# Hybrid transformer stack with latent, recurrent, differential and stick-breaking mixing, plus FFNs

A Trainium2 kernel in raw Bass, and a series of changes to it. Each change is traced through the code, then its result is given.

The kernel carries 256 tokens through a chain of sublayers, with the 2048 features laid out as 16 blocks on the partitions. The SyncEngine streams weight tiles through a ring of 4 slots, PE multiplies them into two alternating `acc` pairs, and the Vector engine evacuates the results, often into the tiles `S[0]` and `S[1]`. ScalarE computes exponentials, roots and splits, turns PSUM results into SBUF tiles, and in the last FFN issues the output DMAs from `ob[0]` and `ob[1]`. Every hand-over is ordered by a named semaphore, in most cases with a running count that a `Tally` keeps, and the Vector engine waits on its own increments through `own` where it reuses its own data. Python loops unroll short sequences, while `T.turns` wraps repeated bodies as hardware loops with a fixed count per turn.

## The inputs

The reference program's inputs, by name, type and shape:

~~~text
x: float32 [1, 256, 2048]
c: float32 [1, 2048]
positions: int32 [1, 256]
w_ada: float32 [1, 2048, 6144]
b_ada: float32 [1, 6144]
w_in: float32 [1, 2048, 4160]
conv_w: float32 [1, 4, 1024]
conv_b: float32 [1, 1024]
w_rg_a: float32 [1, 16, 64, 64]
b_rg_a: float32 [1, 1024]
w_rg_x: float32 [1, 16, 64, 64]
b_rg_x: float32 [1, 1024]
lru_lambda: float32 [1, 1024]
q_a_norm: float32 [1, 512]
w_uq: float32 [1, 512, 1536]
kv_a_norm: float32 [1, 512]
w_ukv: float32 [1, 512, 2048]
q_norm_nope: float32 [1, 128]
q_norm_rope: float32 [1, 64]
k_norm_nope: float32 [1, 128]
k_norm_rope: float32 [1, 64]
w_out: float32 [1, 2048, 2048]
positions_2: int32 [1, 256]
attn_norm_g_2: float32 [2, 2048]
ffn_norm_g_2: float32 [2, 2048]
a_w_qkv_2: float32 [1, 2048, 6144]
a_q_norm_g_2: float32 [1, 128]
a_k_norm_g_2: float32 [1, 128]
a_lambda_q1_2: float32 [1, 128]
a_lambda_k1_2: float32 [1, 128]
a_lambda_q2_2: float32 [1, 128]
a_lambda_k2_2: float32 [1, 128]
a_subln_g_2: float32 [1, 256]
a_w_o_2: float32 [1, 2048, 2048]
kv_norm_g_2: float32 [2048]
b_w_kv_2: float32 [2048, 4096]
b_w_q_2: float32 [1, 2048, 2048]
b_w_o_2: float32 [1, 2048, 2048]
ffn_w_up_2: float32 [2, 2048, 11264]
ffn_conv_w_2: float32 [2, 3, 5632]
ffn_conv_b_2: float32 [2, 5632]
ffn_w_down_2: float32 [2, 5632, 2048]
~~~

## The kernel

This version passes the check below. Parts that the changes do not touch are left out, as marked.

~~~python
from contextlib import ExitStack, contextmanager
import numpy as np
import concourse.bass as bass
from concourse import mybir
F32 = mybir.dt.float32
F32R = mybir.dt.float32r
BF16 = mybir.dt.bfloat16
I32 = mybir.dt.int32
ALU = mybir.AluOpType
ACT = mybir.ActivationFunctionType
AX_X = mybir.AxisListType.X
P = 128
TOK = 256
D = 2048
KT = D // P
D_RNN = 1024
LORA = 512
LT = LORA // P
HEADS = 8
NOPE = 128
ROPE = 64
V_DIM = 128
A_HEADS = 8
B_HEADS = 16
HD = 128
ROT = HD // 4
D_FF = 5632
FT = D_FF // P
GROUP = FT // 2
EPS = 1e-6
LRU_C = 8.0
LAMBDA_INIT = 0.2
SM1 = float(NOPE + ROPE) ** -0.5
SM2 = float(HD) ** -0.5
MASKED = -1e30
TWO_PI = 2 * float(np.pi)
TWO_PI_PARTS = [6.28125, 253 * 2.0 ** -17, 85 * 2.0 ** -24]
TWO_PI_PARTS.append(TWO_PI - sum(TWO_PI_PARTS))
PI_BELOW, HALF_PI = 3.1415925, float(np.pi) / 2
ROUND = 1.5 * 2 ** 23
UK = 4
RING = 4
ADA_COLS = 1024
GATE_COLS = 512
XR, GR, QC, KVC, KR, GA = 0, 1024, 2048, 2560, 3072, 3136
VEC_ROWS = [("c", 16), ("b_ada", 48), ("conv_w", 32), ("conv_b", 8), ("b_rg_a", 8), ("b_rg_x", 8),
# ... lines 47 to 51 left out
VEC = {}
# ... lines 53 to 56 left out
VEC_CONV_W = 2 * P
VEC_CONV_B = VEC_CONV_W + 2 * 3 * FT
VEC_END = VEC_CONV_B + 2 * FT
PACKS = -(-VEC_END // P)
PACK_ROWS = [P, _at - P, P, P, VEC_END - 4 * P]
C_IDENT, C_ONES64, C_TURN, C_TURN_A, C_TRI, C_CAUSAL, C_CHUNK, C_CAP, C_STRICT, C_COLS = range(10)
def constants():
# ... lines 64 to 83 left out
    out[:, 9 * P] = np.tile(inv1, P // len(inv1))
    out[:, 9 * P + 1] = np.tile(inv2, P // len(inv2))
    return out
class Tally:
    def __init__(self, sem):
        self.sem, self.n, self.turn, self.per = sem, 0, None, 0
    def now(self):
        return self.n if self.turn is None else self.turn * self.per + self.n
    def next(self, k=1):
        self.n += k
        return self.sem, self.now()
    def one(self):
        self.n += 1
        return self.sem, 1
SEMAPHORES = [
# ... lines 99 to 138 left out
HEAD_STEPS = ([("q", 0, 4), ("q", 1, 4), ("kv", 0, 4), ("kv", 1, 4), ("kr", 0, 2)]
              + [("nope", g, 1) for g in range(4)] + [("rope", g, 1) for g in range(2)]
              + [("knope", g, 1) for g in range(4)] + [("v", g, 1) for g in range(4)])
N_VECTORS = len(VEC_ROWS) + 2 + 3 + 1
RES_STAGES = 4
UNIT = 64
UNITS = 32 + 48 + 32 + 96 + 32 + 2 * (2 * 88 + 2 * 48) + 96 + 32
# ... lines 146 to 167 left out
def program(nc, t, out, consts):
    ctx = ExitStack()
    with ctx:
        sems = [ctx.enter_context(nc.semaphore(n)) for n in SEMAPHORES]
        sems += [ctx.enter_context(nc.semaphore(f"raw_in{s}")) for s in range(RING)]
        def sb(name, shape, dt=F32):
            return ctx.enter_context(nc.sbuf_tensor(name, [P, *shape], dt))
# ... lines 175 to 189 left out
        S = [sb(f"S{e}", [2, TOK]) for e in range(2)]
# ... lines 191 to 194 left out
        YS = GROUP * 2 * TOK * 4
        ARENA = 32 * 1024
        slab = ctx.enter_context(nc.sbuf_tensor("slab", [P, YS + ARENA], mybir.dt.uint8))
# ... lines 198 to 202 left out
            def __init__(self, prefix, start):
                self.prefix, self.at = prefix, start
            def __call__(self, name, shape, dt=F32):
                n = 4 if dt != BF16 else 2
                where = self.at
                self.at += -(-n * int(np.prod(shape)) // 32) * 32
                assert self.at <= base + YS + ARENA, (self.prefix, name, self.at - base)
                return nc.alloc_sbuf_tensor_at(self.prefix + name, [P, *shape], dt, offset=where)
# ... lines 211 to 234 left out
        LB = [o(f"L{e}", [3 * P]) for e in range(2)]
        AB = [o(f"A{e}", [3 * P]) for e in range(2)]
# ... lines 237 to 239 left out
        UG = [o(f"ug{e}", [2, 2 + TOK]) for e in range(2)]
# ... lines 241 to 243 left out
        acc = [ctx.enter_context(nc.psum_tensor(f"acc{b}", [P, 2, 512], F32)) for b in range(2)]
        sums = ctx.enter_context(nc.psum_tensor("sums", [P, 512], F32))
        scores = ctx.enter_context(nc.psum_tensor("scores", [P, 512], F32))
        turned = ctx.enter_context(nc.psum_tensor("turned", [P, 512], F32))
        mixed = ctx.enter_context(nc.psum_tensor("mixed", [P, 512], F32))
        def const(n, rows=P, cols=P):
            return cst[0:rows, n * P:n * P + cols]
        ident = const(C_IDENT)
        def col(name, k=0):
            at = VEC[name] + k
            return vcol[:, at:at + 1]
        def both(tile):
            return tile[:, :].unsqueeze(1).to_broadcast([P, 2, TOK])
        def two(bank):
            return bank[:, :].rearrange("p (a b) -> p a b", a=2)
        def flat(tile):
            return tile.rearrange("p a b -> p (a b)")
        block = ctx.enter_context(nc.Block())
        @block.sync
        def _(sp):
            T = Tallies(sems)
# ... lines 265 to 274 left out
            def tiles(w, row, cols, rows=UK):
                return w[row:row + rows * P, cols].rearrange("(k p) n -> p k n", p=P)
            def whole(slot):
                return slot.rearrange("p (k n) -> p k n", k=UK)
            def pair(w, cols, blocks=KT, row=0):
                for k in range(0, blocks, UK):
                    n = min(UK, blocks - k)
                    load((lambda slot, n=n: slot[:, 0:n * 256].rearrange("p (k n) -> p k n", k=n),
                          tiles(w, row + k * P, cols, n)))
# ... lines 284 to 326 left out
            def output_product(w, row=0, blocks=KT):
                per = 2 * -(-blocks // UK)
                with T.turns(sp, 4, lo_ready=per) as i:
                    for e in range(2):
                        pair(w, bass.ds(i * 512 + e * 256, 256), blocks, row)
# ... lines 332 to 356 left out
        def _(pool):
            T = Tallies(sems)
# ... lines 359 to 364 left out
        def _(pe):
            T = Tallies(sems)
            units, pairs = [0], [0]
            def pair(right, blocks=KT, before=None, after=None, acc_wait=True, tokens_out=False):
                a = acc[pairs[0] % 2]
                if pairs[0] >= 2:
# ... lines 371 to 394 left out
            def feature_sums(src, weights, out, first=True, last=True):
                for e in range(2):
                    mm = pe.matmul(out, weights, src[:, e, :], start=first and e == 0, stop=last and e == 1)
                return mm
# ... lines 399 to 421 left out
            pe.wait_ge(*T.cols_ready.next())
            pe.matmul(mixed[:, 0:2], ones[:, :], small[:, 0:2], start=True, stop=True).then_inc(T.mixed_ready.sem, 1)
            pe.wait_ge(T.ada_used.sem, 6 + 96)
            pe.wait_ge(*T.mixed_read.next())
# ... lines 426 to 428 left out
            def normed(k):
                if k % 2 == 0:
                    pe.wait_ge(*T.lo_out.next())
            def sums_bank():
                pe.wait_ge(*T.sums_read.next())
# ... lines 434 to 448 left out
            def rope_turn(step):
                what, g, _ = step
                if what in ("q", "kv", "v"):
                    return
                pe.wait_ge(*T.heads_out.next())
                if what in ("kr", "rope"):
                    pe.wait_ge(*T.mixed_read.next())
# ... lines 456 to 492 left out
            def scores_bank():
                if not first_scores[0]:
                    pe.wait_ge(*T.scores_read.next())
                first_scores[0] = False
# ... lines 497 to 506 left out
            def turn_weights(w):
                pe.wait_ge(*T.weights_ready.next())
                pe.wait_ge(*T.turned_read.next())
                for k in range(3):
                    mm = pe.transpose(turned[:, k * P:k * P + P], w[:, k * P:k * P + P], ident)
                mm.then_inc(T.turned_ready.sem, 1)
            def weigh(e, value, wT):
                at = e * TOK
                pe.matmul(mixed[:, at:at + TOK], value(0), wT[:, 0:TOK], start=True, stop=False)
                return pe.matmul(mixed[:, at + P:at + TOK], value(1), wT[:, TOK:TOK + P], start=False, stop=True)
# ... lines 517 to 535 left out
                def in_recurrent(n):
                    if n < 2:
                        latent_scores(2 * it + n)
                    if n == 3:
                        turn_weights(p1[0])
# ... lines 541 to 550 left out
            def residual_product(blocks=KT, squares=True, stored=False, tiles=2):
                T.lo_out.n += blocks // tiles
                ready = T.lo_out.n
                def gated(k):
                    if k in (0, blocks - 2):
                        pe.wait_ge(T.lo_out.sem, ready - (0 if k else 2 // tiles))
                def square_sums(p, first, last):
                    pe.wait_ge(*T.sq_ready.next())
                    if first:
                        sums_bank()
                    feature_sums(sq[p % 2], ones[:, :], sums[:, 0:TOK], first, last).then_inc(T.sums_ready.sem, 1)
                def turn_out(e):
                    pe.wait_ge(*T.res_ready.next())
                    pe.wait_ge(*T.turned_read.next())
                    for j in range(2):
                        for m in range(2):
                            at = m * TOK + j * P
                            mm = pe.transpose(turned[:, at:at + P], fin[e][:, j, m * P:m * P + P], ident)
                    mm.then_inc(T.turned_ready.sem, 1)
                def two_pairs(first):
                    for e in range(2):
                        def after(n):
                            if n == 1 and not (first and e == 0):
                                if squares:
                                    square_sums(1 - e, first and e == 1, False)
                                if stored:
                                    turn_out(1 - e)
                        pair(lambda k: ys[:, k, :], blocks, before=gated if e == 0 else None, after=after)
                per = dict(acc_read=2, lo_ready=2 * -(-blocks // UK))
                if stored:
                    T.res_ready.n = RES_STAGES * KT // 2
                if squares or stored:
                    two_pairs(True)
                    per.update(dict(sq_ready=2) if squares else dict(res_ready=2, turned_read=2))
                with T.turns(pe, 3 if squares or stored else 4, **per):
                    two_pairs(False)
                if squares:
                    square_sums(1, False, True)
                if stored:
                    turn_out(1)
            residual_product()
            def diff_scores(c):
                if c == 0:
                    pe.wait_ge(*T.heads_out.next())
                scores_bank()
                for m in range(2):
                    at, w = m * P, P * (m + 1)
                    pe.matmul(scores[:, at:at + w], qA[:, c, m * P:m * P + P], kA[:, c, 0:w], start=True, stop=False)
                    mm = pe.matmul(scores[:, at + w - P:at + w], identb[:, :], chunkb[:, :], start=False, stop=True)
                mm.then_inc(T.scores_ready.sem, 1)
            def diff_sums(n):
                pe.wait_ge(*T.sq_ready.next())
                sums_bank()
                pe.matmul(sums[:, :], ones[:, :], flat(sq[n][:, :, :]), start=True, stop=True).then_inc(T.sums_ready.sem, 1)
            def diff_turn(src, k):
                pe.wait_ge(*T.heads_out.next(1 + k))
                pe.wait_ge(*T.mixed_read.next())
                pe.matmul(mixed[:, :], const(C_TURN_A), flat(src[:, :, :]), start=True, stop=True)\
                    .then_inc(T.mixed_ready.sem, 1)
            def diff_out():
                pe.wait_ge(*T.mixed_read.next())
                pe.wait_ge(T.turned_read.sem, T.turned_read.now() + 1)
                for d in range(2):
                    mm = weigh(d, lambda m: vA[:, m, d * P:d * P + P], wTA)
                mm.then_inc(T.mixed_ready.sem, 1)
            def diff_out_sums():
                pe.wait_ge(*T.sq_ready.next())
                sums_bank()
                feature_sums(sq[0], ones[:, :], sums[:, 0:TOK]).then_inc(T.sums_ready.sem, 1)
            def two_heads(first):
                for e in range(2):
                    live = not (first and e == 0)
                    def in_q(n):
                        if live and n in (0, 2):
                            diff_scores(n // 2)
                    def in_k(n):
                        if n == 0:
                            diff_sums(0)
                        if live and n == 1:
                            turn_weights(wA)
                        if n == 3:
                            diff_turn(qA, 0)
                    def in_v(n):
# ... lines 634 to 639 left out
                        if n == 3:
                            diff_turn(kA, 1)
                    pair(lambda k: xs[:, k, :], before=None if live else normed, after=in_q)
                    pair(lambda k: xs[:, k, :], after=in_k)
                    pair(lambda k: xs[:, k, :], after=in_v, tokens_out=True)
            two_heads(True)
            with T.turns(pe, A_HEADS // 2 - 1, lo_ready=24, acc_read=6, heads_out=8, scores_read=4, sq_ready=6,
                         sums_read=6, mixed_read=6, weights_ready=2, turned_read=2):
                two_heads(False)
# ... lines 649 to 654 left out
            def ffn(last):
                ready = T.lo_out.n
                T.lo_out.n += KT // 2
                def normed_by(k):
                    if k % 2 == 0:
                        pe.wait_ge(T.lo_out.sem, ready + k // 2 + 1)
                for g in range(2):
                    with T.turns(pe, GROUP // 2, lo_ready=2 * UK, acc_read=2):
                        for e in range(2):
                            pair(lambda k: xs[:, k, :], before=normed_by if (g, e) == (0, 0) else None)
                    residual_product(GROUP, squares=g == 1 and not last, stored=g == 1 and last, tiles=1)
            ffn(False)
            ready = T.lo_out.n
            T.lo_out.n += KT // 2
            def normed_by(k):
                if k % 2 == 0:
                    pe.wait_ge(T.lo_out.sem, ready + k // 2 + 1)
            for part in range(2):
                with T.turns(pe, B_HEADS // 4, lo_ready=8, acc_read=2):
                    for e in range(2):
                        pair(lambda k: xs[:, k, :], before=normed_by if (part, e) == (0, 0) else None,
                             tokens_out=part == 1)
            def stick_scores():
                pe.wait_ge(*T.heads_out.next())
                scores_bank()
                pe.wait_ge(*T.turned_read.next())
# ... lines 681 to 692 left out
            def stick_out():
                pe.wait_ge(*T.probs_out.next(2))
                pe.wait_ge(*T.mixed_read.next())
                for e in range(2):
                    mm = weigh(e, lambda m: vcur[:, m, e * HD:e * HD + HD], AB[e])
                mm.then_inc(T.mixed_ready.sem, 1)
            def stick(n):
                if n == 0:
                    stick_scores()
                if n in (1, 2):
                    stick_sums(n - 1)
                if n == 3:
                    stick_out()
            def two_query_pairs(first):
                for e in range(2):
                    live = not (first and e == 0)
                    pair(lambda k: xs[:, k, :], before=None if live else normed, after=stick if live else None)
# ... lines 710 to 718 left out
        def _(act):
            T = Tallies(sems)
# ... lines 721 to 733 left out
            def hi_to(unit):
                hi(unit - hi_count[0])
            def split(to):
                act.wait_ge(*T.split_me.next())
                f(to[0], to[1], ACT.Copy).then_inc(T.hi_out.sem, 1)
            def root(width, n):
                act.wait_ge(*T.sums_ready.next())
                r = flat(rs[:, :, :])[:, 0:width]
                f(r, sums[:, 0:width], ACT.Ln, scale=1.0 / n, bias=epsc[:, 0:1]).then_inc(*T.sums_read.one())
                act.wait_ge(T.sums_read.sem, T.sums_read.now())
                f(r, r, ACT.Exp, scale=-0.5).then_inc(T.rs_ready.sem, 1)
            def norm_splits():
                for g in range(KT // 2):
                    split((xs[:, 2 * g:2 * g + 2, 0:TOK], tmp[g % 2][:, :, :]))
# ... lines 748 to 754 left out
            act.wait_ge(T.turned_read.sem, T.turned_read.now())
            f(small[:, 8:24], vcol[:, VEC["c"]:VEC["c"] + KT], ACT.Silu).then_inc(T.for_dve.sem, 1)
            for g in range(KT // 2):
                act.wait_ge(*T.turned_ready.next())
                if g >= 2:
                    act.wait_ge(*T.sums_ready.next())
                f(flat(sq[g % 2][:, :, :]), turned[:, :], ACT.Square).then_inc(T.sq_ready.sem, 1)
                f(flat(h[:, 2 * g:2 * g + 2, :]), turned[:, :], ACT.Copy).then_inc(*T.turned_read.one())
            lam = vcol[:, VEC["lru_lambda"]:VEC["lru_lambda"] + 8]
            f(sp8[:, 2, :], lam, ACT.Abs).then_inc(*T.act_step.one())
# ... lines 765 to 769 left out
            act.wait_ge(T.mixed_read.sem, 1)
            f(small[:, 2:4], small[:, 2:4], ACT.Exp).then_inc(T.for_dve.sem, 1)
            act.wait_ge(*T.sums_ready.next())
            root(TOK, D)
# ... lines 774 to 798 left out
            def weights(to, e, scale):
                act.wait_ge(*T.max_ready.next())
                T.scores_ready.n += 1
                for m in range(2):
                    w = f(to[:, m * P:m * P + (m + 1) * P],
                          scores[:, m * P:m * P + (m + 1) * P], ACT.Exp,
                          bias=small[:, 24 + 2 * e + m:25 + 2 * e + m], scale=scale,
                          accum_out=small[:, 28 + 2 * e + m:29 + 2 * e + m])
                w.then_inc(*T.scores_read.one())
            def turned_to(to, width=3 * P):
                act.wait_ge(*T.turned_ready.next())
                f(to, turned[:, 0:width], ACT.Copy).then_inc(*T.turned_read.one())
            for it in range(4):
# ... lines 812 to 820 left out
                for e in range(2):
                    hi_to(u + 11 + e)
                    act.wait_ge(*T.scores_ready.next())
                    for m, name in enumerate(("b_rg_a", "b_rg_x")):
                        w = f(ri[:, e, m * TOK:(m + 1) * TOK], scores[:, m * TOK:(m + 1) * TOK], ACT.Sigmoid,
                              bias=col(name, 2 * it + e))
                    w.then_inc(*T.scores_read.one())
                act.wait_ge(T.scores_read.sem, T.scores_read.now())
                for e in range(2):
                    c = 2 * it + e
                    f(sq[0][:, e, :], ri[:, e, 0:TOK], ACT.Tanh, scale=sp8[:, 0, c:c + 1])
                for e in range(2):
                    c = 2 * it + e
                    w = f(rs[:, e, :], ri[:, e, 0:TOK], ACT.Exp, scale=sp8[:, 1, c:c + 1])
                w.then_inc(T.for_dve.sem, 1)
                act.wait_ge(*T.for_act.next())
                f(sq[0][:, :, :], sq[0][:, :, :], ACT.Sqrt).then_inc(T.for_dve.sem, 1)
                for k, tile in ((0, 2 * it), (1, 8 + 2 * it)):
                    hi_to(u + 12 + 4 * k)
                    act.wait_ge(*T.acc_read.next())
                    f(S[1][:, :, :], S[0][:, :, :], ACT.Silu).then_inc(T.for_dve.sem, 1)
                    split((ys[:, tile:tile + 2, 0:TOK], tmp[0][:, :, :]))
            def residual_product(units=8, squares=True, stored=False):
                def store(e, at, before):
                    act.wait_ge((T.store0, T.store1)[e].sem, before)
                    turned_to(flat(ob[e][:, :, :]), 2 * TOK)
                    act.wait_ge(T.turned_read.sem, T.turned_read.now())
                    act.dma_start(out[0].rearrange("(m p) n -> p m n", p=P)[:, :, at], ob[e][:, :, :])\
                       .then_inc((T.store0, T.store1)[e].sem, 16)
                def two_pairs(first, i=None):
                    for e in range(2):
                        hi(units // 2 - (RING if stored and first and e == 0 else 0))
                        if squares:
                            if not first:
                                act.wait_ge(*T.sums_ready.next())
                            act.wait_ge(*T.res_ready.next())
                            tiles = slice(2 * e, 2 * e + 2) if first else bass.ds(i * 4 + (4 + 2 * e), 2)
                            f(sq[e][:, :, :], h[:, tiles, :], ACT.Square).then_inc(T.sq_ready.sem, 1)
                        if stored and first and e == 1:
                            store(0, slice(0, TOK), 16)
                        if stored and not first:
                            store(1 - e, bass.ds(i * 2 * TOK + (1 + e) * TOK, TOK), i * 16 + 16 * (e + 1))
                if squares or stored:
                    two_pairs(True)
                per = {f"raw_in{s}": units // RING * UNIT for s in range(RING)}
                per.update(unit_used=units)
                if squares:
                    per.update(sums_ready=2, res_ready=2)
                if stored:
                    per.update(turned_ready=2, turned_read=2)
                with T.turns(act, 3 if squares or stored else 4, **per) as i:
                    two_pairs(False, i)
                if squares:
                    act.wait_ge(*T.sums_ready.next())
                    root(TOK, D)
                if stored:
                    store(1, slice(7 * TOK, 8 * TOK), 4 * 16)
                    act.wait_ge(T.store0.sem, 5 * 16)
                    act.wait_ge(T.store1.sem, 5 * 16)
            residual_product()
            norm_splits()
            T.acc_read.n += KT // 2
            def squares_of(tile, n):
                f(sq[n][:, :, :], tile[:, :, :], ACT.Square).then_inc(T.sq_ready.sem, 1)
            def diff_out_squares():
                act.wait_ge(*T.for_act.next())
                squares_of(oA, 0)
            def diff_out_split(tiles):
                root(TOK, 2 * HD)
                split((ys[:, tiles, 0:TOK], tmp[0][:, :, :]))
            def two_heads(first, i=None):
                for e in range(2):
                    live = not (first and e == 0)
                    hi(1)
                    if live:
                        weights(pA[:, 0, :], 0, SM2)
                    hi(2)
                    if live:
                        weights(pA[:, 1, :], 1, SM2)
                    hi(1)
                    act.wait_ge(*T.acc_read.next())
                    squares_of(S[0], 0)
                    hi(1)
# ... lines 904 to 915 left out
                    if live:
                        diff_out_split(slice(0, 2) if first else bass.ds(i * 4 + (2 + 2 * e), 2))
                    hi(1)
                    T.acc_read.n += 1
# ... lines 920 to 927 left out
            diff_out_squares()
            diff_out_split(slice(14, 16))
            residual_product()
            norm_splits()
            def ffn(last):
                for g in range(2):
                    with T.turns(act, GROUP // 2, unit_used=8, for_act=2, split_me=2, raw_in0=2 * UNIT,
                                 raw_in1=2 * UNIT, raw_in2=2 * UNIT, raw_in3=2 * UNIT) as i:
                        for e in range(2):
                            hi(UK)
                            act.wait_ge(*T.for_act.next())
                            f(cv[e][:, :], cv[e][:, :], ACT.Silu).then_inc(T.for_dve.sem, 1)
                            split((ys[:, bass.ds(i * 2 + e, 1), 0:TOK], tmp[e][:, 0:1, :]))
                    residual_product(12, squares=g == 1 and not last, stored=g == 1 and last)
            ffn(False)
            norm_splits()
# ... lines 944 to 948 left out
            def stick_breaks():
                for e, (bank, ready) in enumerate(((scores, T.scores_ready), (turned, T.turned_ready))):
                    act.wait_ge(*ready.next())
                    for src, func, k in ((bank[:, 0:3 * P], ACT.Abs, {}), (LB[e][:, :], ACT.Exp, dict(scale=-1.0)),
# ... lines 953 to 957 left out
            def stick_weights(e):
                act.wait_ge(*T.for_act.next())
                f(AB[e][:, :], AB[e][:, :], ACT.Exp).then_inc(T.probs_out.sem, 1)
            def two_query_pairs(first, i=None):
                for e in range(2):
                    live = not (first and e == 0)
                    hi(1)
                    if live:
# ... lines 966 to 970 left out
                    if live:
                        stick_weights(1)
                        split((ys[:, slice(0, 2) if first else bass.ds(i * 4 + (2 + 2 * e), 2), 0:TOK], tmp[0][:, :, :]))
            two_query_pairs(True)
            with T.turns(act, B_HEADS // 4 - 1, unit_used=8, scores_ready=2, turned_ready=2, act_step=8, for_dve=4,
# ... lines 976 to 987 left out
        def _(dve):
            T = Tallies(sems)
# ... lines 990 to 993 left out
            def step(op):
                op.then_inc(*T.dve_step.one())
            def own(tally=T.dve_step):
                dve.wait_ge(tally.sem, tally.now())
# ... lines 998 to 1004 left out
            def lo(to, src):
                dve.wait_ge(*T.hi_out.next())
                tt(to[:, :, TOK:2 * TOK], src, to[:, :, 0:TOK], ALU.subtract).then_inc(*T.lo_out.one())
            def norm(gain, shift=None, wait=True):
                if wait:
                    dve.wait_ge(*T.rs_ready.next())
                for g in range(KT // 2 + 1):
                    if g < KT // 2:
                        if g >= 2:
                            own(T.lo_out)
                        for e in range(2):
                            k = 2 * g + e
                            w = stt(tmp[g % 2][:, e, :], h[:, k, :], gain(k), rs[:, 0, :], ALU.mult, ALU.mult)
                        if shift:
                            step(w)
                            own()
                            for e in range(2):
                                w = ts(tmp[g % 2][:, e, :], tmp[g % 2][:, e, :], shift(2 * g + e), None, ALU.add)
                        w.then_inc(*T.split_me.one())
                    if g:
                        if g == KT // 2:
                            own(T.split_me)
                        lo(xs[:, 2 * g - 2:2 * g, :], tmp[(g - 1) % 2][:, :, :])
            dve.memset(epsc[:, :], EPS)
            for e, credit in enumerate((T.store0, T.store1)):
                dve.memset(small[:, 45 + e:46 + e], 0.0).then_inc(credit.sem, 16)
            dve.memset(xrp[:, :, 0:3], 0.0)
            step(dve.memset(ones[:, :], 1.0))
            for q in range(6):
                dve.memset(ada[:, q * ADA_COLS:(q + 1) * ADA_COLS], 0.0).then_inc(*T.ada_used.one())
            dve.wait_ge(T.const_in.sem, 16)
            dve.tensor_copy(identb[:, :], ident)
            dve.tensor_copy(causalb[:, :], const(C_CAUSAL))
            dve.tensor_copy(chunkb[:, :], const(C_CHUNK))
            dve.wait_ge(T.pos_in.sem, 32)
            step(dve.tensor_copy(S[1][:, :, :], positions[:, :, :]))
            own()
            ang, turns_of = tmp[0], tmp[1]
            for e in range(2):
                w = ts(ang[:, e, :], S[1][:, e, :], cst[:, 9 * P + e:9 * P + e + 1], None, ALU.mult)
            step(w)
            own()
            step(ts(turns_of[:, :, :], ang[:, :, :], 1.0 / TWO_PI, None, ALU.mult))
            own()
            step(ts(turns_of[:, :, :], turns_of[:, :, :], ROUND, ROUND, ALU.add, ALU.subtract))
            own()
            for part in TWO_PI_PARTS:
                step(stt(ang[:, :, :], turns_of[:, :, :], -part, ang[:, :, :], ALU.mult, ALU.add))
                own()
            step(ts(ang[:, :, :], ang[:, :, :], PI_BELOW, -PI_BELOW, ALU.min, ALU.max))
            own()
            for e, (s, c) in enumerate(((sin1, cos1), (sinA, cosA))):
                dve.tensor_copy(s[:, :], ang[:, e, :])
                w = stt(c[:, :], ang[:, e, :], -1.0, ang[:, e, :], ALU.mult, ALU.max)
# ... lines 1059 to 1063 left out
            dve.wait_ge(T.turned_read.sem, 2)
            tt(small[:, 0:1], col("a_lambda_q1_2"), col("a_lambda_k1_2"), ALU.mult)
            tt(small[:, 1:2], col("a_lambda_q2_2"), col("a_lambda_k2_2"), ALU.mult).then_inc(*T.cols_ready.one())
            for k in range(2):
                ts(small[:, 40 + k:41 + k], col("a_subln_g_2", k), 1.0 - LAMBDA_INIT, None, ALU.mult)
            dve.wait_ge(*T.for_dve.next())
            with T.turns(dve, KT // 2, ada_used=12, **{f"raw_in{s}": 3 * UNIT for s in range(RING)}) as i:
                for n in range(12):
# ... lines 1072 to 1074 left out
                    dve.wait_ge(T.ada_used.sem, T.ada_used.now() - 5)
                    stt(part, raw[:, n % RING, :], small[:, bass.ds(i * 2 + (8 + k), 1)], part, ALU.mult, ALU.add)\
                        .then_inc(*T.ada_used.one())
            dve.wait_ge(*T.mixed_ready.next())
            dve.tensor_copy(small[:, 2:4], mixed[:, 0:2]).then_inc(*T.mixed_read.one())
            dve.wait_ge(*T.for_dve.next())
            e_, s_, s2, p_ = sp8[:, 2, :], tmp[0][:, 0, 0:8], tmp[0][:, 0, 8:16], tmp[0][:, 0, 16:24]
# ... lines 1082 to 1101 left out
            dve.wait_ge(*T.for_dve.next())
            step(tt(small[:, 4:5], small[:, 3:4], small[:, 2:3], ALU.subtract))
            own()
            step(ts(small[:, 4:5], small[:, 4:5], -LAMBDA_INIT, None, ALU.add))
            dve.wait_ge(*T.mixed_ready.next())
            tt(mod[:, :], mixed[:, 0:48], vcol[:, VEC["b_ada"]:VEC["b_ada"] + 48], ALU.add).then_inc(*T.mixed_read.one())
            own(T.mixed_read)
            step(ts(mod[:, KT:2 * KT], mod[:, KT:2 * KT], 1.0, None, ALU.add))
# ... lines 1110 to 1117 left out
                elif what == "kr":
                    evac(S[n % 2][:, 0:1, :], tiles=1, units=units)
                else:
                    evac(S[n % 2][:, :, :], units=units)
            def normed_heads(n):
                what, g, _ = HEAD_STEPS[n]
                if what == "v" or (what in ("q", "kv") and g == 0):
                    return
                dve.wait_ge(*T.rs_ready.next())
                if what in ("q", "kv"):
                    to = qx if what == "q" else kvx
                    for j in range(2):
                        for e in range(2):
                            k = 2 * j + e
                            w = stt(tmp[j][:, e, :], lora_tiles[what][:, k, :], col(what + "_a_norm", k), rs[:, 0, :],
                                    ALU.mult, ALU.mult)
                        w.then_inc(*T.split_me.one())
                    for j in range(2):
                        if j:
                            own(T.split_me)
                        lo(to[:, 2 * j:2 * j + 2, :], tmp[j][:, :, :])
                elif what == "kr":
                    stt(kpe[:, :], S[n % 2][:, 0, :], col("k_norm_rope"), rs[:, 0, :], ALU.mult, ALU.mult)\
                        .then_inc(*T.heads_out.one())
                    own(T.heads_out)
                else:
                    to, gain = {"nope": (qn, "q_norm_nope"), "rope": (qpe, "q_norm_rope"),
                                "knope": (kn, "k_norm_nope")}[what]
                    stt(to[:, 2 * g:2 * g + 2, :], S[n % 2][:, :, :], col(gain), rs[:, :, :], ALU.mult, ALU.mult)\
                        .then_inc(*T.heads_out.one())
                    own(T.heads_out)
            def rotate(x, m, turned_x, cos, sin):
                dve.wait_ge(*T.mixed_ready.next())
                tt(m, turned_x, sin, ALU.mult).then_inc(*T.mixed_read.one())
                step(tt(x, x, cos, ALU.mult))
                own()
                return tt(x, x, m, ALU.add)
            def turned_heads(n):
                what, g, _ = HEAD_STEPS[n]
                if what == "kr":
                    dve.wait_ge(T.table_ready.sem, 4)
                    step(rotate(kpe[:, :], tmp[0][:, 0, :], mixed[:, 0:TOK], cos1[:, :], sin1[:, :]))
                elif what == "rope":
                    step(rotate(qpe[:, 2 * g:2 * g + 2, :], tmp[0][:, :, :], two(mixed), both(cos1), both(sin1)))
            for n in range(len(HEAD_STEPS) + 2):
                if n < len(HEAD_STEPS):
                    raw_heads(n)
                if 0 <= n - 1 < len(HEAD_STEPS):
                    normed_heads(n - 1)
                if 0 <= n - 2 < len(HEAD_STEPS):
                    turned_heads(n - 2)
            def maxima(e, scale):
                dve.wait_ge(*T.scores_ready.next())
                for m in range(2):
                    w = dve.tensor_reduce(small[:, 32 + 2 * e + m:33 + 2 * e + m],
                                          scores[:, m * P:m * P + (m + 1) * P], axis=AX_X, op=ALU.max)
                step(w)
                own()
                ts(small[:, 24 + 2 * e:26 + 2 * e], small[:, 32 + 2 * e:34 + 2 * e], -scale, None, ALU.mult)\
                    .then_inc(*T.max_ready.one())
            def gate(src, gate_tile, to):
                dve.wait_ge(*T.for_dve.next())
                tt(tmp[0][:, :, :], src, gate_tile, ALU.mult).then_inc(*T.split_me.one())
                own(T.split_me)
                lo(to, tmp[0][:, :, :])
            for it in range(4):
                for e in range(2):
                    maxima(e, SM1)
                for e in range(2):
                    dve.wait_ge(*T.scores_read.next())
                    step(dve.reciprocal(small[:, 36 + 2 * e:38 + 2 * e], small[:, 28 + 2 * e:30 + 2 * e]))
                    own()
                    for m in range(2):
                        part = p1[e][:, m * P:m * P + (m + 1) * P]
                        w = ts(part, part, small[:, 36 + 2 * e + m:37 + 2 * e + m], None, ALU.mult)
                    w.then_inc(*T.weights_ready.one())
                evac(xrp[:, :, 3:3 + TOK])
# ... lines 1195 to 1206 left out
                dve.wait_ge(*T.mixed_ready.next())
                dve.tensor_copy(qn[:, 2 * it:2 * it + 2, :], two(mixed)).then_inc(*T.mixed_read.one())
                evac(S[0][:, :, :])
                T.scores_ready.n += 2
# ... lines 1211 to 1228 left out
            def residual_product(blocks=KT, squares=True, stored=False, gated=False):
                units = -(-blocks // UK)
                def two_pairs(first, i=None):
                    for e in range(2):
                        evac(S[e][:, :, :], units=units)
                        at = 2 * e if first else i * 4 + (4 * (squares or stored) + 2 * e)
                        tiles = slice(at, at + 2) if first else bass.ds(at, 2)
                        if gated:
                            for j in range(2):
                                t1 = slice(at + j, at + j + 1) if first else bass.ds(at + j, 1)
                                c = 2 * KT + j + at
                                g1 = mod[:, c:c + 1] if first else mod[:, bass.ds(c, 1)]
                                w = stt(h[:, t1, :], S[e][:, j:j + 1, :], g1, h[:, t1, :], ALU.mult, ALU.add)
                        else:
                            w = tt(fin[e][:, :, :] if stored else h[:, tiles, :], h[:, tiles, :], S[e][:, :, :], ALU.add)
                        if squares or stored:
                            w.then_inc(*T.res_ready.one())
                        else:
                            step(w)
                if squares or stored:
                    two_pairs(True)
                per = dict(unit_used=2 * units, acc_read=2)
                per.update(dict(res_ready=2) if squares or stored else dict(dve_step=2))
                with T.turns(dve, 3 if squares or stored else 4, **per) as i:
                    two_pairs(False, i)
# ... lines 1254 to 1256 left out
            def head_norm(to, src, gain):
                dve.wait_ge(*T.rs_ready.next())
                stt(to[:, :, :], src[:, :, :], col(gain), rs[:, :, :], ALU.mult, ALU.mult).then_inc(*T.heads_out.one())
                own(T.heads_out)
            def head_turn(x):
                rotate(x[0:ROT, :, :], tmp[1][0:ROT, :, :], two(mixed)[0:ROT, :, :], both(cosA)[0:ROT, :, :], both(sinA)[0:ROT, :, :])\
                    .then_inc(*T.heads_out.one())
            def diff_weights():
                dve.wait_ge(*T.scores_read.next(2))
# ... lines 1266 to 1277 left out
            def diff_out(tiles):
                dve.wait_ge(*T.mixed_ready.next())
                dve.tensor_copy(oA[:, :, :], two(mixed)).then_inc(*T.mixed_read.one())
                own(T.mixed_read)
                dve.tensor_copy(small[:, 47:48], oA[:, 0, 0:1]).then_inc(*T.for_act.one())
                dve.wait_ge(*T.rs_ready.next())
                for d in range(2):
                    w = stt(tmp[0][:, d, :], oA[:, d, :], small[:, 40 + d:41 + d], rs[:, 0, :], ALU.mult, ALU.mult)
                w.then_inc(*T.split_me.one())
                own(T.split_me)
                lo(ys[:, tiles, :], tmp[0][:, :, :])
# ... lines 1289 to 1327 left out
                            def tap(j):
                                return vcol[:, bass.ds(i * 2 + (VEC_CONV_W + (layer * 3 + j) * FT + g * GROUP + e), 1)]
# ... lines 1330 to 1363 left out
            def stick_logs(e):
                dve.wait_ge(*T.mixed_ready.next())
                tt(AB[e][:, :], AB[e][:, :], mixed[:, 0:3 * P], ALU.subtract).then_inc(*T.mixed_read.one())
                own(T.mixed_read)
                dve.tensor_copy(small[:, 47:48], AB[e][:, 0:1]).then_inc(*T.for_act.one())
            def stick_out(tiles):
                dve.wait_ge(*T.mixed_ready.next())
                dve.tensor_copy(tmp[0][:, :, :], two(mixed)).then_inc(*T.mixed_read.one())
                own(T.mixed_read)
                dve.tensor_copy(small[:, 47:48], tmp[0][:, 0, 0:1]).then_inc(*T.split_me.one())
                lo(ys[:, tiles, :], tmp[0][:, :, :])
            def last_heads():
                for e, bank_read in enumerate((T.scores_read, T.turned_read)):
                    stick_breaks(e, bank_read)
                    own(bank_read)
                for e in range(2):
                    stick_logs(e)
            def two_query_pairs(first, i=None):
                for e in range(2):
# ... lines 1383 to 1391 left out
                    dve.tensor_copy(vcur[:, :, :], vB[:, :, cols])
                    ts(qB[:, :, :], S[0][:, :, :], SM2, None, ALU.mult).then_inc(*T.heads_out.one())
            two_query_pairs(True)
            with T.turns(dve, B_HEADS // 4 - 1, unit_used=8, acc_read=2, for_dve=4, weights_ready=4, mixed_ready=6,
# ... lines 1396 to 1404 left out
def kernel(**inputs):
# ... lines 1406 to 1409 left out
    for name, value in inputs.items():
        a = np.ascontiguousarray(value)
        arrays[f"in_{name}"] = a
        t[name] = nc.dram_tensor(f"in_{name}", a.shape, mybir.dt.from_np(a.dtype), kind="ExternalInput").ap()
    arrays["in_constants"] = constants()
    consts = nc.dram_tensor("in_constants", arrays["in_constants"].shape, F32, kind="ExternalInput").ap()
    out = nc.dram_tensor("out_x", (1, TOK, D), F32, kind="ExternalOutput").ap()
# ... lines 1417 to 1420 left out
~~~

## The check

Each version is built for the chip and then run in the instruction-level simulator with its race detector on. The run must end, and the outputs must be finite and agree with the reference within bounds. A version can fail by a data race (a PSUM bank conflict among them), a semaphore race, a deadlock, NaN or inf, wrong values, a read of memory that it has not written, or a refusal by the build. The simulator fills memory that was never written with NaN and refuses most reads of bytes that still belong to an earlier tile.

## Change 1, to the kernel above

~~~diff
--- before.py
+++ after.py
@@ -842,7 +842,8 @@
                     split((ys[:, tile:tile + 2, 0:TOK], tmp[0][:, :, :]))
             def residual_product(units=8, squares=True, stored=False):
                 def store(e, at, before):
-                    act.wait_ge((T.store0, T.store1)[e].sem, before)
+                    if before is not None:
+                        act.wait_ge((T.store0, T.store1)[e].sem, before)
                     turned_to(flat(ob[e][:, :, :]), 2 * TOK)
                     act.wait_ge(T.turned_read.sem, T.turned_read.now())
                     act.dma_start(out[0].rearrange("(m p) n -> p m n", p=P)[:, :, at], ob[e][:, :, :])\
@@ -857,9 +858,9 @@
                             tiles = slice(2 * e, 2 * e + 2) if first else bass.ds(i * 4 + (4 + 2 * e), 2)
                             f(sq[e][:, :, :], h[:, tiles, :], ACT.Square).then_inc(T.sq_ready.sem, 1)
                         if stored and first and e == 1:
-                            store(0, slice(0, TOK), 16)
+                            store(0, slice(0, TOK), None)
                         if stored and not first:
-                            store(1 - e, bass.ds(i * 2 * TOK + (1 + e) * TOK, TOK), i * 16 + 16 * (e + 1))
+                            store(1 - e, bass.ds(i * 2 * TOK + (1 + e) * TOK, TOK), i * 16 + 16 * e)
                 if squares or stored:
                     two_pairs(True)
                 per = {f"raw_in{s}": units // RING * UNIT for s in range(RING)}
@@ -874,9 +875,9 @@
                     act.wait_ge(*T.sums_ready.next())
                     root(TOK, D)
                 if stored:
-                    store(1, slice(7 * TOK, 8 * TOK), 4 * 16)
-                    act.wait_ge(T.store0.sem, 5 * 16)
-                    act.wait_ge(T.store1.sem, 5 * 16)
+                    store(1, slice(7 * TOK, 8 * TOK), 3 * 16)
+                    act.wait_ge(T.store0.sem, 4 * 16)
+                    act.wait_ge(T.store1.sem, 4 * 16)
             residual_product()
             norm_splits()
             T.acc_read.n += KT // 2
@@ -1026,8 +1027,6 @@
                             own(T.split_me)
                         lo(xs[:, 2 * g - 2:2 * g, :], tmp[(g - 1) % 2][:, :, :])
             dve.memset(epsc[:, :], EPS)
-            for e, credit in enumerate((T.store0, T.store1)):
-                dve.memset(small[:, 45 + e:46 + e], 0.0).then_inc(credit.sem, 16)
             dve.memset(xrp[:, :, 0:3], 0.0)
             step(dve.memset(ones[:, :], 1.0))
             for q in range(6):
~~~

The change deletes the two `dve.memset` credits to `store0` and `store1`, makes `store` skip its wait when `before` is `None`, and lowers the remaining store waits by 16. Two things are to be checked: whether each lowered wait on `store0` and `store1` equals what earlier stores from the same `ob` buffer add, and whether nothing else relies on the deleted memsets of `small` or their increments.

In the stored `residual_product`, `two_pairs(True)` sends `ob[0]` once, each of the 3 loop turns sends `ob[1]` and then `ob[0]`, and the code after the loop sends `ob[1]`. Each `dma_start` adds 16 to its buffer's semaphore, so four stores bring each to 64. The first `store(0, ...)` has no earlier DMA and passes `None`. In turn `i`, `store(1, ...)` waits for 0, 16, 32 after `i` earlier stores, and `store(0, ...)` waits for 16, 32, 48 after `1 + i`. The last `store(1, ...)` waits for 48 after three, and the final waits want 64 after four. Every wait asks for all earlier DMAs of that buffer and never for its own.

The deleted memsets wrote columns 45 and 46 of `small`; the other printed uses stay within columns 0 to 41 and column 47. Their increments went to `credit.sem` as a literal 16, so `dve_step` and the other tallies keep their counts. They fired at the head of the Vector program, so their 16 ordered no late use of `ob`.

Verdict: it passes the check.

Result: the version passed the check.

## Change 2, on top of change 1

~~~diff
--- before.py
+++ after.py
@@ -858,9 +858,9 @@
                             tiles = slice(2 * e, 2 * e + 2) if first else bass.ds(i * 4 + (4 + 2 * e), 2)
                             f(sq[e][:, :, :], h[:, tiles, :], ACT.Square).then_inc(T.sq_ready.sem, 1)
                         if stored and first and e == 1:
-                            store(0, slice(0, TOK), None)
+                            store(0, slice(0, TOK), 16)
                         if stored and not first:
-                            store(1 - e, bass.ds(i * 2 * TOK + (1 + e) * TOK, TOK), i * 16 + 16 * e)
+                            store(1 - e, bass.ds(i * 2 * TOK + (1 + e) * TOK, TOK), i * 16 + 16 * (e + 1))
                 if squares or stored:
                     two_pairs(True)
                 per = {f"raw_in{s}": units // RING * UNIT for s in range(RING)}
~~~

The change gives the first `store(0, ...)` a wait for 16 again and raises the loop's store waits to `i * 16 + 16 * (e + 1)`, with the credit memsets still absent. Two things are to be checked: whether `store0` can reach 16 before the first `store(0, ...)` issues its DMA, and whether `store1` can reach the loop's value from stores issued before that wait.

`store` emits its wait first, then `turned_to`, then the wait on `turned_read`, and only then the `dma_start` that adds 16 to `(T.store0, T.store1)[e].sem`. `two_pairs(True)` makes one call, `store(0, slice(0, TOK), 16)`, and it is the first store of the run. The version it starts from has no credit memsets, so `store0` is 0 there. The 16 that the wait asks for can come only from the DMAs behind it in ScalarE's own instruction stream, and that stream does not pass the wait.

The loop's waits carry the same shortfall: with `i` = 0, `store(1, ...)` asks for 16 after no store of `ob[1]`, and `store(0, ...)` asks for 32 after one. ScalarE meets the first call before them.

The circle is ScalarE alone: wait, DMA, wait. Its `hi(units // 2)` calls for the loop, six units each, also stand behind it. PE counts 12 `lo_ready` per turn and the Vector engine 12 `unit_used`, so their products starve, and none of them posts `store0`. The program deadlocks.

Verdict: it deadlocks.

Result: the version deadlocked.

~~~text
DeadlockException: Deadlock detected!
simulate(): machine quiescent with 7 timeline(s) still parked — deadlock:
  Core 0: ACT waits for an instruction of its own.
  The program has branches, so an instruction said to be still to come may never run.
  Core 0: ACT is stuck at I-11070 (EventSemaphore, just before kernel.py:810): store0 (Sem137) is 0 and must be >= 16. ACT I-11073 (DMACopy, kernel.py:849) would add 16, but comes 2 instructions after this wait, on the same engine; 1 more instruction would add to it.
  Core 0: PE is stuck at I-8443 (EventSemaphore, just before kernel.py:391): lo_ready (Sem107) is 876 and must be >= 877. PL I-1955 (TensorTensor, kernel.py:362) adds 1 on each pass of its loop, and PL is stuck in that loop at I-1955; 3 more instructions would add to it.
[cut]
~~~

## Change 3, to the kernel above

~~~diff
--- before.py
+++ after.py
@@ -605,7 +605,7 @@
             def diff_turn(src, k):
                 pe.wait_ge(*T.heads_out.next(1 + k))
                 pe.wait_ge(*T.mixed_read.next())
-                pe.matmul(mixed[:, :], const(C_TURN_A), flat(src[:, :, :]), start=True, stop=True)\
+                pe.matmul(mixed[0:ROT, :], const(C_TURN_A, ROT, ROT), flat(src[0:ROT, :, :]), start=True, stop=True)\
                     .then_inc(T.mixed_ready.sem, 1)
             def diff_out():
                 pe.wait_ge(*T.mixed_read.next())
~~~

The change narrows the matmul in `diff_turn` from all partitions to the first `ROT` rows of `mixed`, of the `C_TURN_A` constant and of `src`. Two things are to be checked: whether the `ROT` by `ROT` corner of `C_TURN_A` holds every term those output rows need, and whether every reader of this result in `mixed` stays within rows `0:ROT`.

`const(C_TURN_A, ROT, ROT)` is `cst[0:rows, n * P:n * P + cols]` with `ROT = HD // 4`, which is 32. A matmul sums over the partitions of both operands, so the narrow form drops rows of `src` from 32 up and outputs from 32 up. `head_turn` rotates only `x[0:ROT, :, :]`: `rotate` forms `x` times cosine plus the turned rows times sine, and rows 32 to 127 stay unrotated. A rotation takes each row's partner from the same rotated pair, so the partners of rows below 32 lie below 32. The lines that fill `C_TURN_A` are left out, but by this the corner holds every needed term.

`rotate` waits on `mixed_ready`, and its first `tt` reads `two(mixed)[0:ROT, :, :]` before posting `mixed_read`. The other rows of the bank keep old data that this reader never touches. `diff_out` later waits on `mixed_read`, and each `weigh` opens with `start=True` across 128 partitions. The Trainium skill's PSUM page states that such a matmul clears the written-bits of the bank on every quadrant it writes, so nothing old is accumulated. All waits and increments are unchanged.

Verdict: it passes the check.

Result: the version passed the check.

## Change 4, on top of change 1

~~~diff
--- before.py
+++ after.py
@@ -875,9 +875,9 @@
                     act.wait_ge(*T.sums_ready.next())
                     root(TOK, D)
                 if stored:
-                    store(1, slice(7 * TOK, 8 * TOK), 3 * 16)
-                    act.wait_ge(T.store0.sem, 4 * 16)
-                    act.wait_ge(T.store1.sem, 4 * 16)
+                    store(1, slice(7 * TOK, 8 * TOK), 4 * 16)
+                    act.wait_ge(T.store0.sem, 5 * 16)
+                    act.wait_ge(T.store1.sem, 5 * 16)
             residual_product()
             norm_splits()
             T.acc_read.n += KT // 2
~~~

The change raises the wait of the last `store(1, ...)` to `4 * 16` and the two final waits to `5 * 16`, with the credit memsets still absent. Two things are to be checked: whether `store1` can reach `4 * 16` from the stores issued before the last one, and whether `store0` and `store1` can each reach `5 * 16` from all the output DMAs.

The stores of `ob[1]` before the last one are those of the loop: `T.turns(act, 3 ...)` runs `two_pairs(False, i)` three times, and its `e` = 0 half calls `store(1, ...)` once per turn. Each DMA adds 16, so `store1` stops at 48. The version it starts from has no credit memset that would add another 16. `store(1, slice(7 * TOK, 8 * TOK), 4 * 16)` begins with a wait for 64. The only remaining DMA on `store1` is the one this same call issues, after the wait and after `turned_to`, in the same instruction stream. ScalarE waits for its own later instruction, and 48 never becomes 64.

The final waits hold a second fault. `store0` receives one store from `two_pairs(True)` and three from the loop, 64 in all, against `5 * 16`, which is 80; `store1` with its fourth store would also reach 64. Those lines come after the last `store(1, ...)`, so ScalarE is already stopped. The loop's own waits, `i * 16 + 16 * e`, are met, so the halt falls exactly here and the program cannot end.

Verdict: it deadlocks.

Result: the version deadlocked.

~~~text
DeadlockException: Deadlock detected!
simulate(): machine quiescent with 5 timeline(s) still parked — deadlock:
  Core 0: ACT waits for an instruction of its own.
  The program has branches, so an instruction said to be still to come may never run.
  Core 0: ACT is stuck at I-11181 (EventSemaphore, just before kernel.py:810): store1 (Sem138) is 48 and must be >= 64. ACT I-11184 (DMACopy, kernel.py:849) would add 16, but comes 2 instructions after this wait, on the same engine.
  Core 0: SP is stuck at I-13681 (EventSemaphore): barrier_Pool_Activation_PE_DVE_SP_release (Sem97) is 0 and must be >= 1. PL I-13684 (EventSemaphore) would add 4, but comes 1 instruction after I-13683, where PL is stuck.
[cut]
~~~

## Change 5, on top of change 1

~~~diff
--- before.py
+++ after.py
@@ -605,7 +605,7 @@
             def diff_turn(src, k):
                 pe.wait_ge(*T.heads_out.next(1 + k))
                 pe.wait_ge(*T.mixed_read.next())
-                pe.matmul(mixed[:, :], const(C_TURN_A), flat(src[:, :, :]), start=True, stop=True)\
+                pe.matmul(mixed[0:ROT, :], const(C_TURN_A, ROT, ROT), flat(src[0:ROT, :, :]), start=True, stop=True)\
                     .then_inc(T.mixed_ready.sem, 1)
             def diff_out():
                 pe.wait_ge(*T.mixed_read.next())
~~~

The change makes `diff_turn` multiply only the first `ROT` rows of `src` by the `ROT` by `ROT` corner of `C_TURN_A`, writing only `mixed[0:ROT, :]`. Two things are to be checked: whether `head_turn` and any other reader of that result use only rows `0:ROT` of `mixed`, and whether those rows take no contribution from rows of `src` beyond `ROT`.

`head_turn` passes `two(mixed)[0:ROT, :, :]` to `rotate`, with `x`, `tmp[1]`, `cosA` and `sinA` cut to the same 32 rows. `rotate` waits on `mixed_ready`, reads those rows in one `tt`, and that `tt` posts `mixed_read`. `diff_out` then reads the whole bank on the Vector engine, but what it reads was written by PE's `diff_out`: two `weigh` calls, each starting with `start=True` and writing 128 partitions. PE issues them after `mixed_read.next()`, so rows 32 to 127 are fresh when that reader comes, and the clearing of written-bits covers all four quadrants.

Output row `m` sums `C_TURN_A[k, m]` times `src[k]`. `ROT` is 32 of `HD` = 128, and `rotate` updates only `x[0:ROT, :, :]`. The partner that a rotation mixes into a row is itself a rotated row, so for `m` below 32 the partner has `k` below 32, inside the corner that `const(C_TURN_A, ROT, ROT)` keeps.

The read of `src` is a subset of the old one behind the same `heads_out` wait, and one `mixed_ready` increment still follows each product, so every count stands.

Verdict: it passes the check.

Result: the version passed the check.
